# A change to a kernel

A Trainium2 kernel in raw Bass. Each change is traced through the code before it is run; then its result is given, and at the end why.

## The inputs

From the reference program:

~~~python
D_MODEL = 2048
BATCH = 1
SEQ = 256
DEPTH = 1
CHUNK = 64
WINDOW = 128
WINDOW_CHUNKS = WINDOW // CHUNK
ATTN_WIDTH = D_MODEL // 2
ATTN_HEAD_DIM = 64
ATTN_HEADS = ATTN_WIDTH // ATTN_HEAD_DIM
ATTN_KV_HEADS = max(1, ATTN_HEADS // 8)
ATTN_KV_WIDTH = ATTN_KV_HEADS * ATTN_HEAD_DIM
RET_WIDTH = D_MODEL - ATTN_WIDTH
RET_HEADS = 4
RET_HEAD_DIM = RET_WIDTH // RET_HEADS
D_MIX = ATTN_WIDTH + RET_WIDTH
D_FF = ((8 * D_MODEL // 3 + 255) // 256) * 256
ROPE_BASE = 10000.0
EPS = 1e-6
IN_SPLITS = (ATTN_WIDTH, ATTN_KV_WIDTH, ATTN_KV_WIDTH, RET_WIDTH, RET_WIDTH, RET_WIDTH, RET_WIDTH)
D_IN = sum(IN_SPLITS)
kernel_name = 'hybrid_swa_sink_retention_macaron'
_drawn_inputs = setup_inputs
def setup_inputs(seed: int = 0) -> dict:
    key = jax.random.key(seed)
    ks = jax.random.split(key, 16)
    def normal(k, shape, scale):
        return jax.random.normal(k, shape, jnp.float32) * scale
    return {
        'x': normal(ks[0], (BATCH, SEQ, D_MODEL), 1.0),
        'norm_ffn1_w': 1.0 + normal(ks[1], (DEPTH, D_MODEL), 0.02),
        'ffn1_w_gate': normal(ks[2], (DEPTH, D_MODEL, D_FF), D_MODEL ** -0.5),
        'ffn1_w_up': normal(ks[3], (DEPTH, D_MODEL, D_FF), D_MODEL ** -0.5),
        'ffn1_w_down': normal(ks[4], (DEPTH, D_FF, D_MODEL), D_FF ** -0.5),
        'norm_mix_w': 1.0 + normal(ks[5], (DEPTH, D_MODEL), 0.02),
        'w_in': normal(ks[6], (DEPTH, D_MODEL, D_IN), D_MODEL ** -0.5),
        'attn_sinks': normal(ks[7], (DEPTH, ATTN_HEADS), 1.0),
        'ret_gn_w': 1.0 + normal(ks[8], (DEPTH, RET_WIDTH), 0.02),
        'w_out': normal(ks[9], (DEPTH, D_MIX, D_MODEL), D_MIX ** -0.5),
        'norm_ffn2_w': 1.0 + normal(ks[10], (DEPTH, D_MODEL), 0.02),
        'ffn2_w_gate': normal(ks[11], (DEPTH, D_MODEL, D_FF), D_MODEL ** -0.5),
        'ffn2_w_up': normal(ks[12], (DEPTH, D_MODEL, D_FF), D_MODEL ** -0.5),
        'ffn2_w_down': normal(ks[13], (DEPTH, D_FF, D_MODEL), D_FF ** -0.5),
        'norm_final_w': 1.0 + normal(ks[14], (D_MODEL,), 0.02),
    }
def setup_inputs(seed=0):
    import zlib
    import numpy as np
    out = dict(_drawn_inputs(seed))
    spreads = {}
    factors = {'norm_ffn1_w': 5.322,
     'norm_mix_w': 3.399,
     'attn_sinks': 171.817,
     'ret_gn_w': 64.432,
     'norm_ffn2_w': 32.869,
     'norm_final_w': 21.64}
    for name, (base, spread) in spreads.items():
        noise = np.random.default_rng([zlib.crc32(name.encode()), seed]).standard_normal(out[name].shape)
        drawn = base * np.exp(spread * noise) if base else spread * noise
        out[name] = __import__('jax').numpy.asarray(drawn.astype(out[name].dtype))
    for name, factor in factors.items():
        out[name] = (out[name] * factor).astype(out[name].dtype)
    return out
~~~

## The kernel

This version passes the check below. Parts that the changes do not touch are left out, as marked.

~~~python
from contextlib import ExitStack
import numpy as np
import concourse.bass as bass
from concourse import mybir
P = 128
D = 2048
SEQ = 256
T = SEQ // P
KT = D // P
F = 5632
W = 512
NF = F // W
ND = D // W
D_IN = 5376
WI = 448
NI = D_IN // WI
CH = 64
HD = 64
KV = 2
QUAD = 4
NQ = 16 // QUAD
RH = 4
RD = 256
A_K, A_V, R_Q, R_V, R_G = 1024, 1152, 1280, 3328, 4352
# ... lines 25 to 28 left out
G_FFN = [0, 3 * NF + NI + 4]
G_IN = 3 * NF
G_OUT = G_IN + NI
HALVES = 8 * (G_FFN[1] + 3 * NF)
X_FFN = [2, 2 + 4 * NF + 8]
X_OUT = 2 + 4 * NF
FFN1, MIX, FFN2, FINAL = range(4)
# ... lines 36 to 41 left out
def build(nc, x_d, norms_d, g1, u1, d1, w_in, sinks_d, gn_d, w_out, g2, u2, d2, fw_d, ident_d, cos_d, sin_d,
          decay_d, out_d):
    ffn_w = [(g1, u1, d1), (g2, u2, d2)]
    with ExitStack() as ctx:
        def sb(name, shape, dt=F32, stack=ctx):
            return stack.enter_context(nc.sbuf_tensor(name, shape, dt))
        def sem(name):
            return ctx.enter_context(nc.semaphore(name))
        x = sb("x", [P, T, D])
        xT_hi = sb("xT_hi", [P, KT, SEQ], F32R)
        xT_lo = sb("xT_lo", [P, KT, SEQ], F32R)
# ... lines 53 to 55 left out
        proj = sb("proj", [P, T, D_IN])
        attT_hi = sb("attT_hi", [P, KT // 2, SEQ], F32R)
        attT_lo = sb("attT_lo", [P, KT // 2, SEQ], F32R)
        ident = sb("ident", [P, P])
        norms = sb("norms", [P, 3, KT])
        gn_w = sb("gn_w", [P, 8])
        sinks = sb("sinks", [P, NQ * T * QUAD])
        neg_sinks = sb("neg_sinks", [P, NQ * T * QUAD])
        cos = sb("cos", [P, T, RD // 2])
        sin = sb("sin", [P, T, RD // 2])
        decay = sb("decay", [P, RH, 3 * P])
# ... lines 67 to 75 left out
            hT_hi = sb("hT_hi", [P, 4, SEQ], F32R, ffn)
            hT_lo = sb("hT_lo", [P, 4, SEQ], F32R, ffn)
        q_in = sb("q_in", [P, T, QUAD * HD])
# ... lines 79 to 96 left out
        rqT = probs[:].rearrange("p t h c -> p (t h c)")[:, 0:2 * SEQ].rearrange("p (k s) -> p k s", k=2)
        rkT = probs[:].rearrange("p t h c -> p (t h c)")[:, 2 * SEQ:4 * SEQ].rearrange("p (k s) -> p k s", k=2)
        scores = probsT[:, 0, 0:3 * P]
        y_raw = probsT[:, 1, :].rearrange("p (t c) -> p t c", t=T)
        y = att
        stats = sb("stats", [P, RH, T, 6])
        mv = sb("mv", [P, RH, T, 2])
        var_eps = sb("var_eps", [P, RH, T])
        gn_rstd = sb("gn_rstd", [P, RH, T])
        ps = ctx.enter_context(nc.psum_tensor("ps", [P, 8, W], F32))
        B_GATE, B_UP, B_DOWN = 0, 2, 4
        raw_loaded = [sem(f"raw_loaded{s}") for s in range(RAW)]
        x_loaded = [sem(f"x_loaded{n}") for n in range(ND)]
        consts_loaded = sem("consts_loaded")
        mix_consts = sem("mix_consts")
# ... lines 112 to 125 left out
        hT_turned = sem("hT_turned")
        hT_hi_ready = sem("hT_hi_ready")
        hT_lo_ready = sem("hT_lo_ready")
        x_added = sem("x_added")
        proj_ready = sem("proj_ready")
        neg_sinks_ready = sem("neg_sinks_ready")
        k_turned = sem("k_turned")
        kT_ready = sem("kT_ready")
        kT_zeroed = sem("kT_zeroed")
        v_ready = sem("v_ready")
        q_in_ready = sem("q_in_ready")
        kT_in_ready = sem("kT_in_ready")
        v_in_ready = sem("v_in_ready")
        q_turned = sem("q_turned")
# ... lines 140 to 153 left out
        attT_lo_ready = sem("attT_lo_ready")
        rot = sem("rot")
        gate_ready = sem("gate_ready")
        rqk_turned = sem("rqk_turned")
        rqT_ready = sem("rqT_ready")
        rkT_ready = sem("rkT_ready")
        scores_done = sem("scores_done")
        scores_ready = sem("scores_ready")
        ret_done = sem("ret_done")
        stats_done = sem("stats_done")
        mv_ready = sem("mv_ready")
        var_eps_ready = sem("var_eps_ready")
        gn_ready = sem("gn_ready")
        y_raw_ready = sem("y_raw_ready")
        y_ready = sem("y_ready")
        y_turned = sem("y_turned")
        retT_hi_ready = sem("retT_hi_ready")
        retT_lo_ready = sem("retT_lo_ready")
# ... lines 172 to 174 left out
        def f32(ap):
            return ap.bitcast(F32)
# ... lines 177 to 180 left out
        def _(sp):
            def load(g, s, src, width=W):
                if not (isinstance(g, int) and g == 0):
                    sp.wait_ge(lo_ready, 8 * g + 2 * s - 6)
                dst = raw[:, s, :].rearrange("p (k c) -> p k c", k=4)[:, :, 0:width]
# ... lines 186 to 201 stand in the diff
                    g = 3 * i + (G_FFN[f] - 1)
                    load_ffn_in(f, g, i)
                    load_ffn_down(f, g + 2, i - 1)
                load_ffn_down(f, G_FFN[f] + 3 * NF - 1, NF - 1)
            xv = x_d.rearrange("(t p) c -> p t c", p=P)
            sp.dma_start(ident[:], ident_d).then_inc(consts_loaded, 16)
# ... lines 208 to 215 stand in the diff
                    load(b + G_IN, s, rows(w_in, 4 * P * s, b * WI, WI), WI)
            for part in range(2):
                for n in range(ND):
                    for u in range(2):
# ... lines 220 to 223 left out
            for t in range(T):
                for n in range(ND):
                    sp.wait_ge(out_ready, ND * t + n + 1)
# ... lines 227 to 229 left out
        def _(pe):
            def half(g, k, a_hi, a_lo, kt, bank, first, last, width=W):
                pe.wait_ge(lo_ready, 8 * g + (k + 1))
                for j in range(2):
                    for t in range(T):
                        out = ps[:, bank + t, 0:width]
                        xh, xl = (a[:, kt + j, t * P:(t + 1) * P] for a in (a_hi, a_lo))
                        wh, wl = (w[:, k % LEAD, j, 0:width] for w in (w_hi, w_lo))
                        pe.matmul(out, xh, wh, start=first and j == 0, stop=False)
                        pe.matmul(out, xh, wl, start=False, stop=False)
                        mm = pe.matmul(out, xl, wh, start=False, stop=last and j == 1)
                mm.then_inc(half_used, 1)
            def turn(bank, col, src):
                return pe.transpose(ps[0:src.shape[1], bank, col:col + P], src, ident[:])
            def turn_x(norm, n):
# ... lines 245 to 248 left out
                bank = (B_GATE, B_UP, B_DOWN, B_UP)[n]
                if n == 3:
                    pe.wait_ge(xT_lo_ready, 4 * norm + 2)
                elif n == 0 and norm == MIX:
                    pe.wait_ge(silu_done, T * NF)
                elif n == 1 and norm == MIX:
                    pe.wait_ge(h_ready, T * NF)
                elif n == 0 and norm == FFN2:
                    pe.wait_ge(rkT_ready, RH)
                    pe.wait_ge(rqT_ready, RH)
                elif n == 1 and norm == FFN2:
                    pe.wait_ge(retT_lo_ready, RH)
                    pe.wait_ge(y_raw_ready, T * RH)
                for j in range(4):
                    for t in range(T):
# ... lines 264 to 274 stand in the diff
                pe.wait_ge(x_added, 4 * i + (X_FFN[f] - 1))
                for b in range(2):
                    for j in range(2):
                        for t in range(T):
                            mm = turn(B_DOWN + b, j * SEQ + t * P, h[:, t, (2 * b + j) * P:(2 * b + j + 1) * P])
# ... lines 280 to 290 stand in the diff
                if tail and f == 0:
                    turn_x(MIX, 2)
                    turn_x(MIX, 3)
            def ffn(f):
                norm = (FFN1, FFN2)[f]
                wide(norm, G_FFN[f], B_GATE)
# ... lines 297 to 305 stand in the diff
                turn_h(f, NF - 1)
                down(f, G_FFN[f] + 3 * NF - 1, NF - 1, tail=True)
            def logits(quad):
                pe.wait_ge(kT_ready, 3)
                pe.wait_ge(qT_ready, quad)
                pe.wait_ge(kT_in_ready, quad)
                for t in range(T):
                    for hh in range(QUAD):
                        for c in range(2):
                            n = CH if t == 0 and c == 0 else 2 * CH
                            mm = pe.matmul(ps[c * CH:(c + 1) * CH, B_DOWN + 2 + t, hh * P:hh * P + n],
                                           qT[:, t, hh * P + c * CH:hh * P + (c + 1) * CH],
                                           kT[:, t, c, 0:n], start=True, stop=True)
                mm.then_inc(logits_ready, 1)
            def weigh(quad):
                pe.wait_ge(probsT_a, quad)
                pe.wait_ge(probsT_b, quad)
                pe.wait_ge(v_in_ready, quad)
                for t in range(T):
                    for hh in range(QUAD):
                        for c in range(2):
                            col = (t * QUAD + hh) * HD
                            mm = pe.matmul(ps[c * CH:(c + 1) * CH, B_DOWN + 2, col:col + HD],
                                           probsT[:, t, hh * P + c * CH:hh * P + (c + 1) * CH],
                                           v[:, t, c, :], start=True, stop=True)
# ... lines 331 to 362 stand in the diff
                                        mm = turn(B_DOWN + 3, k2 * SEQ + t * P, att[:, t, k2 * P:(k2 + 1) * P])
                                mm.then_inc(att_turned, 1)
                with pe.Fori(0, 2) as i:
                    pair(i)
                pe.wait_ge(proj_ready, 2 + 3)
                for g in range(KV):
                    for t in range(T):
                        mm = turn(B_DOWN, (g * T + t) * P, proj[:, t, A_K + g * HD:A_K + (g + 1) * HD])
                mm.then_inc(k_turned, 1)
                pe.wait_ge(kT_ready, 3)
                with pe.Fori(1, NQ + 1) as quad:
                    pair(quad + 1, quad)
            def retention_start(hd):
                pe.wait_ge(rot, 6 * (hd + 1))
                pe.wait_ge(proj_ready, 2 + NI)
                if hd:
                    pe.wait_ge(rqT_ready, hd)
                    pe.wait_ge(rkT_ready, hd)
                for qk in range(2):
                    for dt in range(2):
                        for t in range(T):
                            c0 = R_Q + qk * RH * RD + hd * RD + dt * P
                            mm = turn(B_GATE + qk, dt * SEQ + t * P, proj[:, t, c0:c0 + P])
                mm.then_inc(rqk_turned, 1)
            def retention_scores(hd):
# ... lines 388 to 391 left out
                for m in range(T):
                    for dt in range(2):
                        mm = pe.matmul(ps[:, B_UP, 2 * P * m:2 * P * m + SEQ - m * P], rkT[:, dt, m * P:(m + 1) * P],
                                       rqT[:, dt, m * P:SEQ], start=dt == 0, stop=dt == 1)
                mm.then_inc(scores_done, 1)
            def retention_out(hd):
                pe.wait_ge(scores_ready, hd + 1)
                if hd:
                    pe.wait_ge(y_raw_ready, T * hd)
                for t in range(T):
                    for m in range(t + 1):
                        c0 = 2 * P * m + (t - m) * P
                        mm = pe.matmul(ps[:, B_UP + 1, t * RD:(t + 1) * RD], scores[:, c0:c0 + P],
                                       proj[:, m, R_V + hd * RD:R_V + (hd + 1) * RD], start=m == 0, stop=m == t)
                mm.then_inc(ret_done, 1)
            def retention_turn(hd):
                pe.wait_ge(y_ready, hd + 1)
                for k2 in range(2):
# ... lines 410 to 442 stand in the diff
            def split(g, k, first=False):
                g, k = g + k // 8, k % 8
                s = k // 2
                if not first:
                    act.wait_ge(half_used, 8 * g + (k + 1 - LEAD))
                if k % 2 == 0:
                    act.wait_ge(raw_loaded[s], 16 * g + 16)
                dst = w_hi[:, k % LEAD, :, :].rearrange("p k c -> p (k c)")
                act.activation(dst, raw[:, s, (k % 2) * HALF:(k % 2 + 1) * HALF], ACT.Copy).then_inc(hi_ready, 1)
            def position(g, k):
                if not (isinstance(g, int) and 8 * g + k + LEAD >= HALVES):
                    split(g, k + LEAD)
            def xT(norm, n):
                act.wait_ge(xT_turned, 4 * norm + n + 1)
                bank = (B_GATE, B_UP, B_DOWN, B_UP)[n]
                for j in range(4):
                    kt = 4 * n + j
                    a = act.activation(xT_hi[:, kt, :], ps[:, bank + j // 2, (j % 2) * SEQ:(j % 2 + 1) * SEQ],
                                       ACT.Copy, scale=norms[:, norm, kt:kt + 1])
                a.then_inc(xT_hi_ready, 1)
            def squares(norm, n):
                if norm == FFN1:
                    act.wait_ge(x_loaded[n], 16)
                else:
                    act.wait_ge(x_added, {MIX: X_FFN[0] + 4 * (NF - 1), FFN2: X_OUT + 4,
                                          FINAL: X_FFN[1] + 4 * (NF - 1)}[norm] + n + 1)
                for t in range(T):
                    c = T * (4 * norm + n) + t
                    if c >= T:
                        act.wait_ge(sq_ready, c - T + 1)
                    act.activation(junk[:, t, :], x[:, t, n * W:(n + 1) * W], ACT.Square,
                                   accum_out=sq[:, norm, t, n:n + 1]).then_inc(sq_ready, 1)
            def silu(f, g, i):
                act.wait_ge(half_used, 8 * g + 8)
                for t in range(T):
                    if not (isinstance(i, int) and f == 0):
                        act.wait_ge(h_ready, 2 * i + (22 * f + t - 1))
                    act.activation(sg[:, t, :], ps[:, B_GATE + t, :], ACT.Silu,
                                   scale=rstd[:, (FFN1, FFN2)[f], t:t + 1]).then_inc(silu_done, 1)
            def hT(f, i):
                for b in range(2):
                    act.wait_ge(hT_turned, 2 * i + (22 * f + b + 1))
                    act.activation(hT_hi[:, 2 * b:2 * b + 2, :].rearrange("p k s -> p (k s)"), ps[:, B_DOWN + b, :],
                                   ACT.Copy).then_inc(hT_hi_ready, 1)
            def ffn(f):
# ... lines 488 to 493 stand in the diff
                with act.Fori(1, NF) as i:
# ... lines 495 to 501 stand in the diff
                g = g0 + 3 * NF - 1
                hT(f, NF - 1)
                for k in range(8):
                    position(g, k)
                    if f == 0:
                        if k in (3, 5):
                            xT(MIX, (k - 3) // 2)
                            squares(MIX, (k - 3) // 2)
# ... lines 510 to 516 left out
            def proj_out(b, bank):
                act.wait_ge(half_used, 8 * b + (8 * G_IN + 8))
                for t in range(T):
                    a = act.activation(proj[:, t, bass.ds(b * WI, WI)], ps[:, bank + t, 0:WI], ACT.Copy,
                                       scale=rstd[:, MIX, t:t + 1])
                a.then_inc(proj_ready, 1)
            def in_pair(i, j=None):
                for k in range(16):
                    position(2 * i + G_IN, k)
                    if k == 7:
                        proj_out(2 * i, B_GATE)
                    if k == 15:
# ... lines 529 to 540 stand in the diff
                                c = t * QUAD + hh
                                a = act.activation(probs[:, t, hh, :], ps[:, B_DOWN + 2 + t, hh * P:(hh + 1) * P],
                                                   ACT.Exp, bias=neg_m[:, c:c + 1], scale=HD ** -0.5,
                                                   accum_out=den[:, c:c + 1])
# ... lines 545 to 604 stand in the diff
            def split(g, k):
                g, k = g + k // 8, k % 8
                dve.wait_ge(hi_ready, 8 * g + (k + 1))
                flat = "p k c -> p (k c)"
                dve.tensor_tensor(w_lo[:, k % LEAD, :, :].rearrange(flat),
                                  raw[:, k // 2, (k % 2) * HALF:(k % 2 + 1) * HALF],
                                  f32(w_hi[:, k % LEAD, :, :].rearrange(flat)), ALU.subtract).then_inc(lo_ready, 1)
            def position(g, k):
                if not (isinstance(g, int) and 8 * g + k + LEAD >= HALVES):
                    split(g, k + LEAD)
            def xT(norm, n):
                dve.wait_ge(xT_hi_ready, 4 * norm + n + 1)
                bank = (B_GATE, B_UP, B_DOWN, B_UP)[n]
                for j in range(4):
                    kt = 4 * n + j
                    a = dve.scalar_tensor_tensor(out=xT_lo[:, kt, :],
                                                 in0=ps[:, bank + j // 2, (j % 2) * SEQ:(j % 2 + 1) * SEQ],
                                                 scalar=norms[:, norm, kt:kt + 1], in1=f32(xT_hi[:, kt, :]),
                                                 op0=ALU.mult, op1=ALU.subtract)
                a.then_inc(xT_lo_ready, 1)
            def mean_square(norm):
                dve.wait_ge(sq_ready, T * (4 * norm + 4))
                dve.tensor_reduce(ms[:, norm, :], sq[:, norm, :, :], AX.X, ALU.add).then_inc(ms_added, 1)
                dve.wait_ge(ms_added, norm + 1)
                dve.tensor_scalar(ms_eps[:, norm, :], ms[:, norm, :], 1.0 / D, EPS, ALU.mult,
                                  ALU.add).then_inc(ms_ready, 1)
            def gated(f, g, i):
                dve.wait_ge(half_used, 8 * g + 16)
                for t in range(T):
                    dve.wait_ge(silu_done, 2 * i + (22 * f + t + 1))
                    if not (isinstance(i, int) and f == 0) and t == 0:
                        dve.wait_ge(hT_turned, 2 * i + 22 * f)
                    dve.scalar_tensor_tensor(out=h[:, t, :], in0=ps[:, B_UP + t, :],
                                             scalar=rstd[:, (FFN1, FFN2)[f], t:t + 1], in1=sg[:, t, :],
                                             op0=ALU.mult, op1=ALU.mult).then_inc(h_ready, 1)
            def hT(f, i):
                for b in range(2):
                    dve.wait_ge(hT_hi_ready, 2 * i + (22 * f + b + 1))
                    dve.tensor_tensor(hT_lo[:, 2 * b:2 * b + 2, :].rearrange("p k s -> p (k s)"),
                                      ps[:, B_DOWN + b, :],
                                      f32(hT_hi[:, 2 * b:2 * b + 2, :].rearrange("p k s -> p (k s)")),
                                      ALU.subtract).then_inc(hT_lo_ready, 1)
            def add(g, k, n, scale):
                dve.wait_ge(half_used, 8 * g + (k + 1))
                for t in range(T):
                    xb = x[:, t, n * W:(n + 1) * W]
                    a = dve.scalar_tensor_tensor(out=xb, in0=ps[:, B_DOWN + 2 * (n % 2) + t, :], scalar=scale,
                                                 in1=xb, op0=ALU.mult, op1=ALU.add)
                a.then_inc(x_added, 1)
            def ffn(f):
# ... lines 655 to 660 stand in the diff
                with dve.Fori(1, NF) as i:
# ... lines 662 to 668 stand in the diff
                        if k >= 16 and k % 2:
                            add(g, k, (k - 16) // 2, 0.5)
# ... lines 671 to 679 stand in the diff
                        xT(MIX, 2)
                        xT(MIX, 3)
                        mean_square(MIX)
            def in_pair(i, j=None):
                for k in range(16):
# ... lines 685 to 691 stand in the diff
                        dve.wait_ge(soft, 4 * j + 1)
                        dve.tensor_reduce(lmax[:], ps[:, B_DOWN + 2:B_DOWN + 4, :].rearrange(
                            "p t (h c) -> p (t h) c", h=QUAD), AX.X, ALU.max).then_inc(soft, 1)
                        dve.wait_ge(soft, 4 * j + 2)
                        dve.scalar_tensor_tensor(out=neg_m[:], in0=lmax[:], scalar=-HD ** -0.5,
                                                 in1=neg_sinks[:, bass.ds(8 * j, 8)], op0=ALU.mult,
                                                 op1=ALU.min).then_inc(neg_m_ready, 1)
# ... lines 699 to 719 stand in the diff
                                          f32(attT_hi[:, bass.ds(2 * j, 2), :]),
# ... lines 721 to 734 stand in the diff
            dve.wait_ge(kT_zeroed, 1)
            turned = ps[0:HD, B_DOWN, :].rearrange("p (g t c) -> p g t c", g=KV, t=T)
            dve.tensor_copy(kT_all[:, :, :, 1, :], turned).then_inc(kT_ready, 1)
            dve.tensor_copy(kT_all[:, :, :, 0, 0:CH], turned[:, :, :, 0:CH]).then_inc(kT_ready, 1)
            dve.tensor_copy(kT_all[:, :, 1, 0, CH:2 * CH], turned[:, :, 0, CH:2 * CH]).then_inc(kT_ready, 1)
# ... lines 740 to 789 stand in the diff
            dve.wait_ge(fw_loaded, 16)
            for t in range(T):
                for n in range(ND):
                    xb = x[:, t, n * W:(n + 1) * W]
                    dve.scalar_tensor_tensor(out=xb, in0=xb, scalar=rstd[:, FINAL, t:t + 1],
                                             in1=proj[:, 0, n * W:(n + 1) * W], op0=ALU.mult,
                                             op1=ALU.mult).then_inc(out_ready, 1)
# ... lines 797 to 878 left out
            "decay": tiles.transpose(1, 0, 2).astype(np.float32)}
# ... lines 880 to 907 left out
~~~

## The check

Each version is built for the chip and then run in the instruction-level simulator with its race detector on. The run must end, and the outputs must be finite and agree with the reference within bounds. A version can fail by a data race, a semaphore race, a deadlock, NaN or inf, wrong values, a read of memory that it has not written, or a refusal by the build. The simulator fills memory that was never written with NaN and refuses most reads of bytes that still belong to an earlier tile.

## Change 1, to the kernel above

~~~diff
--- before.py
+++ after.py
@@ -186,16 +186,20 @@
                 sp.dma_start(dst, src).then_inc(raw_loaded[s], 16)
             def rows(w, r0, c0, width=W):
                 return w[bass.ds(r0, 4 * P), bass.ds(c0, width)].rearrange("(k p) c -> p k c", p=P)
-            def load_ffn_in(f, g, i):
+            def load_ffn_in(f, g, i, loaded=0):
                 for part in range(2):
                     for s in range(4):
-                        load(g + part, s, rows(ffn_w[f][part], 4 * P * s, i * W))
+                        if 4 * part + s >= loaded:
+                            load(g + part, s, rows(ffn_w[f][part], 4 * P * s, i * W))
             def load_ffn_down(f, g, i):
                 for s in range(4):
                     load(g, s, rows(ffn_w[f][2], i * W, s * W))
             def load_ffn(f):
-                load_ffn_in(f, G_FFN[f], 0)
-                if f == 1:
+                load_ffn_in(f, G_FFN[f], 0, 2 * (f == 0))
+                if f == 0:
+                    for t, t_d in ((sinks, sinks_d), (gn_w, gn_d), (cos, cos_d), (sin, sin_d), (decay, decay_d)):
+                        sp.dma_start(t[:], t_d).then_inc(mix_consts, 16)
+                else:
                     sp.wait_ge(retT_lo_ready, RH)
                     sp.dma_start(proj[:, 0, 0:D], fw_d.partition_broadcast(P)).then_inc(fw_loaded, 16)
                 with sp.Fori(1, NF) as i:
@@ -208,8 +212,8 @@
             sp.dma_start(norms[:], norms_d).then_inc(consts_loaded, 16)
             for n in range(ND):
                 sp.dma_start(x[:, :, n * W:(n + 1) * W], xv[:, :, n * W:(n + 1) * W]).then_inc(x_loaded[n], 16)
-            for t, t_d in ((sinks, sinks_d), (gn_w, gn_d), (cos, cos_d), (sin, sin_d), (decay, decay_d)):
-                sp.dma_start(t[:], t_d).then_inc(mix_consts, 16)
+                if n < 2:
+                    load(0, n, rows(g1, 4 * P * n, 0))
             load_ffn(0)
             with sp.Fori(0, NI) as b:
                 for s in range(4):
@@ -264,11 +268,15 @@
                         kt = 4 * n + j
                         mm = turn(bank + j // 2, (j % 2) * SEQ + t * P, x[:, t, kt * P:(kt + 1) * P])
                 mm.then_inc(xT_turned, 1)
-            def wide(norm, g, bank, width=W):
+            def wide(norm, g, bank, width=W, h_of=None):
                 for k in range(8):
                     if norm is not None and k % 2 == 0:
                         pe.wait_ge(xT_lo_ready, 4 * norm + k // 2 + 1)
                     half(g, k, xT_hi, xT_lo, 2 * k, bank, k == 0, k == 7, width)
+                    if norm is not None and bank == B_GATE and k in (1, 3):
+                        turn_x(norm, (k + 3) // 2)
+                    if h_of is not None and k == 1:
+                        turn_h(*h_of)
             def turn_h(f, i):
                 c = 11 * f + i
                 pe.wait_ge(h_ready, 2 * c + 2)
@@ -280,11 +288,12 @@
                     mm.then_inc(hT_turned, 1)
             def down(f, g, i, tail=False):
                 c = 11 * f + i
-                pe.wait_ge(hT_lo_ready, 2 * c + 2)
                 for n in range(ND):
                     if n > 0:
                         pe.wait_ge(x_added, 4 * i + (X_FFN[f] + n - 1))
                     for u in range(2):
+                        if n == 0:
+                            pe.wait_ge(hT_lo_ready, 2 * c + (u + 1))
                         half(g, 2 * n + u, hT_hi, hT_lo, 2 * u, B_DOWN + 2 * (n % 2), u == 0, u == 1)
                     if tail and f == 0 and n in (1, 2):
                         turn_x(MIX, n - 1)
@@ -297,9 +306,8 @@
                 wide(norm, G_FFN[f] + 1, B_UP)
                 with pe.Fori(1, NF) as i:
                     g = 3 * i + (G_FFN[f] - 1)
-                    turn_h(f, i - 1)
                     pe.wait_ge(silu_done, 2 * i + 22 * f)
-                    wide(None, g, B_GATE)
+                    wide(None, g, B_GATE, h_of=(f, i - 1))
                     pe.wait_ge(h_ready, 2 * i + 22 * f)
                     wide(None, g + 1, B_UP)
                     down(f, g + 2, i - 1)
@@ -331,32 +339,32 @@
                 mm.then_inc(pv_done, 1)
             def in_projection():
                 def pair(i, quad=None):
-                    if quad is not None:
-                        pe.wait_ge(kT_ready, 3)
-                        pe.wait_ge(q_in_ready, quad)
-                        for t in range(T):
-                            for hh in range(QUAD):
-                                mm = turn(B_DOWN + t, hh * P, q_in[:, t, hh * HD:(hh + 1) * HD])
-                        mm.then_inc(q_turned, 1)
                     for e in range(2):
                         pe.wait_ge(proj_ready, 2 * i + (e + 1))
                         for k in range(8):
                             if quad is None and k % 2 == 0:
                                 pe.wait_ge(xT_lo_ready, 4 * MIX + k // 2 + 1)
-                            if quad is not None and (e, k) == (0, 1):
+                            if quad is not None and (e, k) == (0, 3):
                                 pe.wait_ge(attT_lo_ready, quad)
                             half(2 * i + (G_IN + e), k, xT_hi, xT_lo, 2 * k, B_GATE + 2 * e, k == 0, k == 7, WI)
                             if quad is not None and (e, k) == (0, 1):
+                                pe.wait_ge(kT_ready, 3)
+                                pe.wait_ge(q_in_ready, quad)
+                                for t in range(T):
+                                    for hh in range(QUAD):
+                                        mm = turn(B_DOWN + t, hh * P, q_in[:, t, hh * HD:(hh + 1) * HD])
+                                mm.then_inc(q_turned, 1)
+                            if quad is not None and (e, k) == (0, 3):
                                 logits(quad)
-                            if quad is not None and (e, k) == (0, 6):
+                            if quad is not None and (e, k) == (1, 0):
                                 pe.wait_ge(probs_ready, quad)
                                 for t in range(T):
                                     for hh in range(QUAD):
                                         mm = turn(B_DOWN + t, hh * P, probs[:, t, hh, :])
                                 mm.then_inc(probs_turned, 1)
-                            if quad is not None and (e, k) == (1, 1):
+                            if quad is not None and (e, k) == (1, 2):
                                 weigh(quad)
-                            if quad is not None and (e, k) == (1, 4):
+                            if quad is not None and (e, k) == (1, 5):
                                 pe.wait_ge(att_ready, quad)
                                 for k2 in range(2):
                                     for t in range(T):
@@ -410,33 +418,37 @@
                     for t in range(T):
                         mm = turn(B_UP, k2 * SEQ + t * P, y[:, t, k2 * P:(k2 + 1) * P])
                 mm.then_inc(y_turned, 1)
-            for n in range(ND):
-                if n == 0:
-                    pe.wait_ge(consts_loaded, 32)
-                turn_x(FFN1, n)
+            pe.wait_ge(consts_loaded, 32)
+            turn_x(FFN1, 0)
+            turn_x(FFN1, 1)
             ffn(0)
             in_projection()
-            pe.wait_ge(attT_lo_ready, 1 + NQ)
-            for n in range(ND):
-                retention_start(n)
-                if n >= 2:
-                    pe.wait_ge(x_added, X_OUT + n - 1)
-                for k in range(4):
-                    half(G_OUT, 4 * n + k, attT_hi, attT_lo, 2 * k, B_DOWN + 2 * (n % 2), k == 0, k == 3)
+            retention_start(0)
+            for q in range(32):
+                n, k = q // 4 % ND, q % 4
+                if q < 16:
+                    if n == 0:
+                        pe.wait_ge(attT_lo_ready, 1 + k + 1)
+                    if n >= 2 and k == 0:
+                        pe.wait_ge(x_added, X_OUT + n - 1)
+                    half(G_OUT, q, attT_hi, attT_lo, 2 * k, B_DOWN + 2 * (n % 2), k == 0, k == 3)
+                else:
+                    if n == 0:
+                        pe.wait_ge(retT_lo_ready, k + 1)
                     if k == 0:
+                        pe.wait_ge(x_added, X_OUT + 4 + n - 1)
+                    half(G_OUT, q, xT_hi, xT_lo, 8 + 2 * k, B_DOWN + 2 * (n % 2), k == 0, k == 3)
+                if q < 16:
+                    if k == 1:
                         retention_scores(n)
-                    if k == 1:
+                    if k == 2:
                         retention_out(n)
-                retention_turn(n)
-            pe.wait_ge(retT_lo_ready, RH)
-            for n in range(ND):
-                pe.wait_ge(x_added, X_OUT + 4 + n - 1)
-                for k in range(4):
-                    half(G_OUT + 2, 4 * n + k, xT_hi, xT_lo, 8 + 2 * k, B_DOWN + 2 * (n % 2), k == 0, k == 3)
-                    if k == 1 and n in (1, 2):
-                        turn_x(FFN2, n - 1)
-            turn_x(FFN2, 2)
-            turn_x(FFN2, 3)
+                    if k == 3 and n < 3:
+                        retention_start(n + 1)
+                if q % 4 == 0 and 4 <= q <= 16:
+                    retention_turn(q // 4 - 1)
+                if q in (22, 26):
+                    turn_x(FFN2, (q - 22) // 4)
             ffn(1)
         @block.scalar
         def _(act):
@@ -488,6 +500,10 @@
                 g0 = G_FFN[f]
                 for k in range(16):
                     position(g0, k)
+                    if k in (1, 3):
+                        xT((FFN1, FFN2)[f], (k + 3) // 2)
+                    if k in (2, 3, 4, 5) and (f == 0 or k > 3):
+                        squares((FFN1, FFN2)[f], k - 2)
                     if k == 7:
                         act.wait_ge(rstd_ready, (FFN1, FFN2)[f] + 1)
                         silu(f, g0, 0)
@@ -495,7 +511,7 @@
                     g = 3 * i + (g0 - 1)
                     for k in range(24):
                         position(g, k)
-                        if k == 0:
+                        if k == 1:
                             hT(f, i - 1)
                         if k == 7:
                             silu(f, g, i)
@@ -529,12 +545,12 @@
                         proj_out(2 * i + 1, B_UP)
                     if j is None:
                         continue
-                    if k == 0:
+                    if k == 1:
                         act.wait_ge(q_turned, j + 1)
                         act.activation(qT.rearrange("p t c -> p (t c)"),
                                        ps[0:HD, B_DOWN:B_DOWN + 2, :].rearrange("p t c -> p (t c)"),
                                        ACT.Copy).then_inc(qT_ready, 1)
-                    if k == 2:
+                    if k == 4:
                         act.wait_ge(neg_m_ready, j + 1)
                         for t in range(T):
                             for hh in range(QUAD):
@@ -545,60 +561,55 @@
                         a.then_inc(probs_ready, 1)
                         act.wait_ge(sink_m_ready, j + 1)
                         act.activation(sink_e[:], sink_m[:], ACT.Exp).then_inc(sink_e_ready, 1)
-                    if k == 6:
+                    if k == 8:
                         act.wait_ge(probs_turned, j + 1)
                         act.activation(probsT[:, 0, :], ps[:, B_DOWN, :], ACT.Copy).then_inc(probsT_a, 1)
-                    if k == 12:
+                    if k == 13:
                         act.wait_ge(att_turned, j + 1)
                         act.activation(attT_hi[:, bass.ds(2 * j, 2), :], ps[:, B_DOWN + 3, :].rearrange(
                             "p (k s) -> p k s", k=2), ACT.Copy).then_inc(attT_hi_ready, 1)
             act.wait_ge(consts_loaded, 32)
-            for n in range(ND):
+            act.sem_inc(proj_ready, 2)
+            for n in range(2):
                 xT(FFN1, n)
-                squares(FFN1, n)
-                split(0, n, first=True)
+                split(0, 2 * n, first=True)
+                split(0, 2 * n + 1, first=True)
             ffn(0)
-            act.sem_inc(proj_ready, 2)
             act.wait_ge(rstd_ready, MIX + 1)
             with act.Fori(0, 2) as i:
                 in_pair(i)
             with act.Fori(0, NQ) as j:
                 in_pair(j + 2, j)
-            for n in range(ND):
-                for k in range(4):
-                    position(G_OUT, 4 * n + k)
-                    if k == 0:
-                        act.wait_ge(rqk_turned, n + 1)
-                        act.activation(rqT.rearrange("p k s -> p (k s)"), ps[:, B_GATE, :],
-                                       ACT.Copy).then_inc(rqT_ready, 1)
-                        gate = proj[:, :, R_G + n * RD:R_G + (n + 1) * RD]
-                        if n == 0:
-                            act.wait_ge(proj_ready, 2 + NI)
-                        act.activation(gate, gate, ACT.Silu).then_inc(gate_ready, 1)
-                    if k == 2:
-                        act.wait_ge(gn_ready, n + 1)
-                        act.wait_ge(y_raw_ready, T * (n + 1))
-                        if n:
-                            act.wait_ge(y_turned, n)
-                        for t in range(T):
-                            a = act.activation(y[:, t, :], y_raw[:, t, :], ACT.Copy, scale=gn_rstd[:, n, t:t + 1])
-                        a.then_inc(y_ready, 1)
-                    if k == 3:
-                        act.wait_ge(y_turned, n + 1)
-                        for k2 in range(2):
-                            a = act.activation(xT_hi[:, 8 + 2 * n + k2, :], ps[:, B_UP, k2 * SEQ:(k2 + 1) * SEQ],
-                                               ACT.Copy, scale=gn_w[:, 2 * n + k2:2 * n + k2 + 1])
-                        a.then_inc(retT_hi_ready, 1)
-            for k in range(16):
-                position(G_OUT + 2, k)
-                if k in (6, 10):
-                    xT(FFN2, (k - 6) // 4)
-                    squares(FFN2, (k - 6) // 4)
-                if k == 15:
-                    for n in (2, 3):
-                        xT(FFN2, n)
-                    for n in (2, 3):
-                        squares(FFN2, n)
+            for q in range(32):
+                position(G_OUT, q)
+                if q == 0 or q in (3, 7, 11):
+                    hd = (q + 1) // 4
+                    act.wait_ge(rqk_turned, hd + 1)
+                    act.activation(rqT.rearrange("p k s -> p (k s)"), ps[:, B_GATE, :],
+                                   ACT.Copy).then_inc(rqT_ready, 1)
+                    gate = proj[:, :, R_G + hd * RD:R_G + (hd + 1) * RD]
+                    if hd == 0:
+                        act.wait_ge(proj_ready, 2 + NI)
+                    act.activation(gate, gate, ACT.Silu).then_inc(gate_ready, 1)
+                if q % 4 == 3 and q < 16:
+                    hd = q // 4
+                    act.wait_ge(gn_ready, hd + 1)
+                    act.wait_ge(y_raw_ready, T * (hd + 1))
+                    if hd:
+                        act.wait_ge(y_turned, hd)
+                    for t in range(T):
+                        a = act.activation(y[:, t, :], y_raw[:, t, :], ACT.Copy, scale=gn_rstd[:, hd, t:t + 1])
+                    a.then_inc(y_ready, 1)
+                if q % 4 == 0 and 4 <= q <= 16:
+                    hd = q // 4 - 1
+                    act.wait_ge(y_turned, hd + 1)
+                    for k2 in range(2):
+                        a = act.activation(xT_hi[:, 8 + 2 * hd + k2, :], ps[:, B_UP, k2 * SEQ:(k2 + 1) * SEQ],
+                                           ACT.Copy, scale=gn_w[:, 2 * hd + k2:2 * hd + k2 + 1])
+                    a.then_inc(retT_hi_ready, 1)
+                if q in (22, 26):
+                    xT(FFN2, (q - 22) // 4)
+                    squares(FFN2, (q - 22) // 4)
             ffn(1)
         @block.vector
         def _(dve):
@@ -655,6 +666,10 @@
                 g0 = G_FFN[f]
                 for k in range(16):
                     position(g0, k)
+                    if k in (1, 3):
+                        xT((FFN1, FFN2)[f], (k + 3) // 2)
+                    if k == 5:
+                        mean_square((FFN1, FFN2)[f])
                     if k == 15:
                         dve.wait_ge(rstd_ready, (FFN1, FFN2)[f] + 1)
                         gated(f, g0, 0)
@@ -662,7 +677,7 @@
                     g = 3 * i + (g0 - 1)
                     for k in range(24):
                         position(g, k)
-                        if k == 0:
+                        if k == 1:
                             hT(f, i - 1)
                         if k == 15:
                             gated(f, g, i)
@@ -671,9 +686,12 @@
                 g = g0 + 3 * NF - 1
                 hT(f, NF - 1)
                 for k in range(8):
-                    position(g, k)
+                    if k < 7:
+                        position(g, k)
                     if k % 2:
                         add(g, k, k // 2, 0.5)
+                    if k == 7:
+                        position(g, k)
                     if f == 0 and k in (3, 5):
                         xT(MIX, (k - 3) // 2)
                     if f == 0 and k == 7:
@@ -685,7 +703,7 @@
                     position(2 * i + G_IN, k)
                     if j is None:
                         continue
-                    if k == 1:
+                    if k == 3:
                         dve.wait_ge(logits_ready, j + 1)
                         first = ps[0:CH, B_DOWN + 2, :].rearrange("p (h c) -> p h c", h=QUAD)
                         dve.memset(first[:, :, CH:2 * CH], -3.0e38).then_inc(soft, 1)
@@ -699,21 +717,21 @@
                         dve.wait_ge(neg_m_ready, j + 1)
                         dve.tensor_tensor(sink_m[:], sinks[:, bass.ds(8 * j, 8)], neg_m[:],
                                           ALU.add).then_inc(sink_m_ready, 1)
-                    if k == 6:
+                    if k == 8:
                         dve.wait_ge(sink_e_ready, j + 1)
                         dve.tensor_tensor(den2[:], den[:], sink_e[:], ALU.add).then_inc(soft, 1)
                         dve.wait_ge(soft, 4 * j + 3)
                         dve.reciprocal(rden[:], den2[:]).then_inc(soft, 1)
                         dve.wait_ge(probs_turned, j + 1)
                         dve.tensor_copy(probsT[:, 1, :], ps[:, B_DOWN + 1, :]).then_inc(probsT_b, 1)
-                    if k == 9:
+                    if k == 10:
                         dve.wait_ge(pv_done, j + 1)
                         dve.wait_ge(soft, 4 * j + 4)
                         dve.tensor_tensor(att[:].rearrange("p t (h d) -> p (t h) d", h=QUAD),
                                           ps[:, B_DOWN + 2, :].rearrange("p (h d) -> p h d", d=HD),
                                           rden[:].unsqueeze(2).to_broadcast([P, T * QUAD, HD]),
                                           ALU.mult).then_inc(att_ready, 1)
-                    if k == 12:
+                    if k == 13:
                         dve.wait_ge(attT_hi_ready, j + 1)
                         dve.tensor_tensor(attT_lo[:, bass.ds(2 * j, 2), :],
                                           ps[:, B_DOWN + 3, :].rearrange("p (k s) -> p k s", k=2),
@@ -721,14 +739,14 @@
                                           ALU.subtract).then_inc(attT_lo_ready, 1)
             dve.sem_inc(x_added, X_FFN[0])
             dve.sem_inc(attT_lo_ready, 1)
+            dve.wait_ge(consts_loaded, 32)
+            for n in range(2):
+                xT(FFN1, n)
+                split(0, 2 * n)
+                split(0, 2 * n + 1)
+            ffn(0)
             dve.wait_ge(mix_consts, 16 * 5)
             dve.tensor_scalar(neg_sinks[:], sinks[:], -1.0, None, ALU.mult).then_inc(neg_sinks_ready, 1)
-            dve.wait_ge(consts_loaded, 32)
-            for n in range(ND):
-                xT(FFN1, n)
-                split(0, n)
-            mean_square(FFN1)
-            ffn(0)
             with dve.Fori(0, 2) as i:
                 in_pair(i)
             dve.wait_ge(k_turned, 1)
@@ -740,50 +758,46 @@
             dve.wait_ge(neg_sinks_ready, 1)
             with dve.Fori(0, NQ) as j:
                 in_pair(j + 2, j)
-            for n in range(ND):
-                for k in range(4):
-                    position(G_OUT, 4 * n + k)
-                    if k == 0:
-                        dve.wait_ge(rqk_turned, n + 1)
-                        dve.tensor_copy(rkT.rearrange("p k s -> p (k s)"),
-                                        ps[:, B_GATE + 1, :]).then_inc(rkT_ready, 1)
-                        dve.wait_ge(scores_done, n + 1)
-                        dve.tensor_tensor(scores, ps[:, B_UP, 0:3 * P], decay[:, n, :],
-                                          ALU.mult).then_inc(scores_ready, 1)
-                    if k == 1:
-                        dve.wait_ge(ret_done, n + 1)
-                        for t in range(T):
-                            dve.bn_stats(stats[:, n, t, :], ps[:, B_UP + 1, t * RD:(t + 1) * RD]).then_inc(stats_done, 1)
-                        for t in range(T):
-                            dve.wait_ge(stats_done, T * n + t + 1)
-                            dve.bn_aggr(mv[:, n, t, :], stats[:, n, t, :]).then_inc(mv_ready, 1)
-                        dve.wait_ge(gate_ready, n + 1)
-                        dve.wait_ge(mv_ready, T * (n + 1))
-                        if n:
-                            dve.wait_ge(y_ready, n)
-                        for t in range(T):
-                            dve.scalar_tensor_tensor(out=y_raw[:, t, :], in0=ps[:, B_UP + 1, t * RD:(t + 1) * RD],
-                                                     scalar=mv[:, n, t, 0:1],
-                                                     in1=proj[:, t, R_G + n * RD:R_G + (n + 1) * RD],
-                                                     op0=ALU.subtract, op1=ALU.mult).then_inc(y_raw_ready, 1)
-                    if k == 3:
-                        dve.wait_ge(retT_hi_ready, n + 1)
-                        for k2 in range(2):
-                            a = dve.scalar_tensor_tensor(
-                                out=xT_lo[:, 8 + 2 * n + k2, :], in0=ps[:, B_UP, k2 * SEQ:(k2 + 1) * SEQ],
-                                scalar=gn_w[:, 2 * n + k2:2 * n + k2 + 1], in1=f32(xT_hi[:, 8 + 2 * n + k2, :]),
-                                op0=ALU.mult, op1=ALU.subtract)
-                        a.then_inc(retT_lo_ready, 1)
-                        add(G_OUT, 4 * n + 3, n, 1.0)
-            for k in range(16):
-                position(G_OUT + 2, k)
-                if k % 4 == 3:
-                    add(G_OUT + 2, k, k // 4, 1.0)
-                if k in (6, 10):
-                    xT(FFN2, (k - 6) // 4)
-            xT(FFN2, 2)
-            xT(FFN2, 3)
-            mean_square(FFN2)
+            for q in range(32):
+                position(G_OUT, q)
+                if q % 4 == 3:
+                    add(G_OUT, q, q // 4 % ND, 1.0)
+                if q == 0 or q in (3, 7, 11):
+                    hd = (q + 1) // 4
+                    dve.wait_ge(rqk_turned, hd + 1)
+                    dve.tensor_copy(rkT.rearrange("p k s -> p (k s)"), ps[:, B_GATE + 1, :]).then_inc(rkT_ready, 1)
+                if q % 4 == 1 and q < 16:
+                    hd = q // 4
+                    dve.wait_ge(scores_done, hd + 1)
+                    dve.tensor_tensor(scores, ps[:, B_UP, 0:3 * P], decay[:, hd, :], ALU.mult).then_inc(scores_ready, 1)
+                if q % 4 == 2 and q < 16:
+                    hd = q // 4
+                    dve.wait_ge(ret_done, hd + 1)
+                    for t in range(T):
+                        dve.bn_stats(stats[:, hd, t, :], ps[:, B_UP + 1, t * RD:(t + 1) * RD]).then_inc(stats_done, 1)
+                    for t in range(T):
+                        dve.wait_ge(stats_done, T * hd + t + 1)
+                        dve.bn_aggr(mv[:, hd, t, :], stats[:, hd, t, :]).then_inc(mv_ready, 1)
+                    dve.wait_ge(gate_ready, hd + 1)
+                    dve.wait_ge(mv_ready, T * (hd + 1))
+                    if hd:
+                        dve.wait_ge(y_ready, hd)
+                    for t in range(T):
+                        dve.scalar_tensor_tensor(out=y_raw[:, t, :], in0=ps[:, B_UP + 1, t * RD:(t + 1) * RD],
+                                                 scalar=mv[:, hd, t, 0:1],
+                                                 in1=proj[:, t, R_G + hd * RD:R_G + (hd + 1) * RD],
+                                                 op0=ALU.subtract, op1=ALU.mult).then_inc(y_raw_ready, 1)
+                if q % 4 == 0 and 4 <= q <= 16:
+                    hd = q // 4 - 1
+                    dve.wait_ge(retT_hi_ready, hd + 1)
+                    for k2 in range(2):
+                        a = dve.scalar_tensor_tensor(
+                            out=xT_lo[:, 8 + 2 * hd + k2, :], in0=ps[:, B_UP, k2 * SEQ:(k2 + 1) * SEQ],
+                            scalar=gn_w[:, 2 * hd + k2:2 * hd + k2 + 1], in1=f32(xT_hi[:, 8 + 2 * hd + k2, :]),
+                            op0=ALU.mult, op1=ALU.subtract)
+                    a.then_inc(retT_lo_ready, 1)
+                if q in (22, 26):
+                    xT(FFN2, (q - 22) // 4)
             ffn(1)
             mean_square(FINAL)
             dve.wait_ge(rstd_ready, FINAL + 1)
~~~

### Trace

1. The hunks, in order.
   - SP: `load_ffn_in` gains `loaded`. Two g1 loads move between the x loads, and the mix constant DMAs move after the first FFN loads.
   - PE: `wide` gains `turn_x` at k = 1, 3 and `turn_h` at k = 1. `down` waits per half on `hT_lo_ready`. The quad positions in `pair` shift by about two halves. The G_OUT section becomes one q loop of 32.
   - ACT and DVE: xT, squares and mean_square move into `ffn`, hT goes to k = 1, the attention positions shift, and the G_OUT loops are rewritten. `sem_inc(proj_ready, 2)` moves, and in DVE `ffn` the last position follows the last add.

2. The SP loads. The new line is `load(0, n, rows(g1, 4 * P * n, 0))`, where `rows(w, r0, c0, width=W)` gives c0 = 0. The old call used `rows(ffn_w[f][part], 4 * P * s, i * W)` with i = 0, so the slices agree. `load_ffn_in(f, G_FFN[f], 0, 2 * (f == 0))` skips s = 0, 1 of part 0. For g = 0 `load` waits on nothing. Part 1 waits `lo_ready >= 8 + 2s - 6`, so s = 0 needs 2, which is the two halves of slot 0. The mix constants now follow part 1 on SP. Part 1, s = 3 needs lo_ready 8, so DVE must reach split 7 without `mix_consts`. The `mix_consts` wait now stands after `ffn(0)` on DVE, so no cycle forms. The consumers of `sinks`, `gn_w` and `decay` on DVE and ACT come after that wait, or after semaphores from DVE.

3. The start of FFN1. LEAD is on an omitted line. The old prologue split n = 0..3 with `first=True`, and `position` splits k + LEAD, so LEAD = 4. New ACT: xT(0), split 0, 1, xT(1), split 2, 3, which also gives 4. Split(0,0) waits `raw_loaded[0] >= 16`, and k = 2 waits slot 1. Both slots are loaded early. Split k = 1 and k = 3 inherit their wait from the previous split on ACT.

4. PE in `wide(FFN1, 0, B_GATE)`. k = 0 waits `xT_lo_ready >= 1`, k = 2 waits 2. After k = 1 comes `turn_x(2)` into B_DOWN (banks 4, 5), after k = 3 `turn_x(3)` into B_UP (2, 3), with the wait `xT_lo_ready >= 4*norm + 2`. k = 4 waits 3, k = 6 waits 4. ACT after position(0,1), that is split 5 (needing half_used 2), runs xT(2); position k = 3 is split 7 (half_used 4), then xT(3). DVE mirrors. Split 4 on ACT needs half_used 1, and PE halves 0 and 1 need lo_ready 1 and 2. PE does not wait for xT(2) until half 4; half 4 needs lo_ready 5 from split 4, which stands earlier in DVE. No cycle. Bank 2, 3 use by `wide(.., B_UP)` follows k = 6's wait on xT_lo_ready 4, so turn 3 has been read.

5. squares order. `squares` chains `sq_ready` with c = T(4 norm + n) + t. For f = 0, k = 2, 3, 4, 5 give n = 0..3. For f = 1, k = 4, 5 give n = 2, 3, with 0, 1 in the q loop at 22, 26. DVE `mean_square` at k = 5 needs sq_ready 8. ACT's squares(3) follows ACT position 5, split 9, which needs half_used 6. Half 6 (index 5) needs lo_ready 6, produced at DVE position 1. raw slot 0 of g = 1 needs lo_ready 2, closed. `rstd_ready` is produced on an omitted engine (probably gpsimd, from ms_ready); ACT waits for it at k = 7. DVE's position 6 onward follows mean_square, which does not wait for rstd. ACT squares(3) needs for f = 1 `x_added >= X_OUT + 4 + 4`, all adds of the second half of G_OUT. The last comes at DVE q = 31, after position(G_OUT, 31), before ffn(1). This closes.

6. Does ACT's `squares` of FFN2 at q = 22 fit? n = 0 needs X_OUT + 5, from add at q = 19. n = 1 at q = 26 needs q = 23's add. PE turns at 22 and 26 carry waits on omitted lines; the x_added values are presumably the same.

7. `turn_x(FFN2, 0)` writes B_GATE (0, 1) after `rkT_ready`, `rqT_ready >= RH`, both from q = 11, earlier on all engines. `turn_x(FFN2, 1)` writes banks 2, 3 after retT_lo_ready 4 and y_raw_ready 8. `turn_x(FFN2, 2)` writes banks 4, 5 at k = 1 of `wide(FFN2)`. Those banks hold the n = 2 output of G_OUT+3. Its add is x_added X_OUT + 7, and PE waits `X_OUT + 4 + n - 1` at n = 3, k = 0, that is X_OUT + 6, which covers n = 1 only. The turn for n = 2 reads x block 2, so it must wait for x_added X_OUT + 7 on the omitted lines 245 to 248, just as the old code did after its loop. That is the same bank's release. `turn_x(FFN2, 3)` likewise waits for the add of n = 3, and its banks 2, 3 are covered by the xT_lo_ready wait.

8. MIX turns stay in `down`: n = 1, 2 then 2, 3. `wide(None, ...)` skips turn_x, so only `ffn`'s opening gets it. The B_UP opening call has a norm, but `bank == B_GATE` excludes it.

9. `turn_h` inside `wide(h_of=(f, i-1))` at k = 1. It writes B_DOWN banks 4, 5 after `x_added >= 4i + X_FFN - 1` (i its own argument) and h_ready. ACT hT at k = 1 follows position 1 (half_used from k = 1 at most of this g). PE's later half 2, 3 need splits already made. `gated` at k = 15 waits hT_turned 2i + 22f, satisfied. `down` waits hT_lo_ready 2c + 1 for u = 0, 2c + 2 for u = 1. hT_hi is overwritten by hT of the next trip on ACT: it waits hT_turned, and PE turns after the earlier `down`, in order. Writing banks 4, 5 for the first `turn_h`, after turn_x(2) was read, is covered by xT_lo_ready 4 at k = 6 of the opening.

10. DVE `ffn` tail: at k = 7 position comes after add. Split 11 into the next stage needs hi_ready only; ACT's position 7 waits half_used of half 7, k + 1 - LEAD. The add waits half 7, which PE issues with lo_ready 8, produced at position 3. No cycle.

11. The attention pair. q turns after (0,1); ACT copies qT at k = 1; logits after (0,3) wait qT_ready. Logits write banks 6, 7 after attT_lo_ready quad, whose seed is 1. (0,3) waits for attT of the previous quad, whose last bank-7 reader is DVE k = 13. Turns of q write banks 4, 5, earlier holding probs turns: read before weigh, whose probsT_a and probsT_b waits PE has passed. DVE logits work is at k = 3; ACT exp at k = 4; probs turn after half 8; ACT probsT at k = 8, DVE at k = 8; weigh after half 10; DVE at k = 10; att turn after half 13; ACT and DVE at k = 13. Lookahead: at DVE k = 3 split 7 is done, so PE reaches half 3 and logits. ACT k = 4 makes split 8 before exp; PE half 8 needs lo_ready for index 8, made at DVE k = 4, and DVE's k = 3 only needs logits. At DVE k = 8 `sink_e_ready` is from ACT k = 4. At k = 10, split 14 is done and PE half 10 precedes weigh. At k = 13, PE half 13 precedes the turn. proj_out at ACT k = 7 waits half 8 of g; PE's (1,0) waits proj_ready 2i + 2, the previous trip's k = 15. No cycle.

12. Does q_in for the quad arrive? q_in_ready and the copies are on omitted gpsimd lines; PE reading later is only a delay. logits reads qT before the next q turn overwrites it: ACT writes qT on q_turned, which PE signals after logits of the preceding quad.

13. `sem_inc(proj_ready, 2)` before `ffn(0)`: PE's first pair waits proj_ready 1, 2, meant for seeds, and bank reuse. Waits on proj_ready after ffn hold banks 0 to 3, guarded otherwise. At PE e = 0, bank 0 was last holding xT(MIX, 0), read per xT_lo_ready; k = 0 waits only xT_lo 4*MIX + 1. e = 1 writes banks 2, 3 after k = 6 waited for 4. Bank 1 is covered by xT(0). Closed. Other engines on proj_ready wait beyond 2.

14. The retention loop. `retention_start(0)` waits proj_ready 2 + NI = 14 and rot 6, and needs banks 0, 1. Its `rqT` lies in `probs`, and `scores` in probsT. ACT writes rqT at q = 0 on rqk_turned, after PE's probs turn. DVE writes rkT likewise.

15. PE q = 0..3 wait attT_lo_ready k + 2. Bank 4 at q = 0: the last user is the quad-4 probs turn, read before weigh. Bank 6, 7 at n = 1, q = 4: att_turned in bank 7 read by attT_lo_ready 5, which q = 3 waited. retention_scores(0) after q = 1 writes B_UP bank 2, last read by proj_out, covered by proj_ready 14; retention_out after q = 2 writes bank 3. DVE multiplies at q = 1 and runs stats at q = 2.

16. `retention_start(1)` after q = 3 waits rqT_ready 1, rot 12; it writes banks 0, 1 whose copies are done. ACT q = 3 overwrites rqT for hd 1 on rqk_turned 2, which PE signals after scores(0). In ACT at q = 3, the rqT copy and gate precede y(0), which needs gn_ready. From ACT, DVE y_raw at q = 2 needs gate_ready 1 only. DVE q = 3 has add(q = 3) needing half 3, then rkT. PE half 3 needs only attT and lo_ready. Closed.

17. `retention_turn(0)` after q = 4 waits y_ready 1 and writes bank 2, cols 0 to 511. scores(0) were read by DVE, ordered through y. ACT q = 4 reads y_turned 1, DVE q = 4 retT_hi_ready 1. Then PE `retention_scores(1)` after q = 5 rewrites bank 2, whose readers are ACT xT_hi at q = 4 and DVE xT_lo at q = 4. Its waits are on lines 388 to 391, and formerly the same hazard stood: turn(n-1), then start(n), scores(n), with retT_lo_ready in the natural place. In addition DVE q = 5's split comes after q = 4's retT write; half 5 needs lo_ready 6, made at DVE q = 1, which is no cover. The deciding wait is left out.

18. ACT overwrites xT_hi[8..15] while in-projection reads finished, by proj_ready 14. y = att is written at q = 3: att was turned earlier. y(1) at q = 7 waits y_turned 1. y_raw(1) waits y_ready 1. scores(1) into probsT at DVE q = 5: retention_out(0) read it, ret_done 1 was waited at q = 2. The second half q = 16..31: q = 16 waits `retT_lo_ready >= 1`, and `retention_turn(3)` follows half 16. q = 17, 18, 19 wait 2, 3, 4. DVE split 20 and then retT at q = 16, before add at 19. Half 16's bank 4 wait is X_OUT + 3, covering n = 2's add. SP's w_out order is left out but `part, n, u` matches 4n + k.

19. Forecast. The semaphore counts, splits (32 halves, positions through G_OUT + 4) and bank reuses close. The riskiest new access is `retention_scores(n)` rewriting bank 2 behind `retention_turn(n-1)`, whose wait sits in left-out lines placed as before; next is `turn_x(norm, 2)` into banks 4 and 5, closed by its wait for the x block added from them. A pass is the likelier outcome.

Verdict before the run: it passes the check (chance of passing: 73 in 100).

### Result

The version failed with a data race.

~~~text
PsumBankConflict: PSUM bank conflict (core 0): PE WRITE(ps) and the earlier Activation READ(ps) both use PSUM bank 5, partitions 0-31, and nothing orders them: the earlier instruction is Activation instruction #328 and engine PE is only synchronized with Activation instructions through #327.
Prior Instruction I-3429 : ACT Activation wait:S[hT_turned]>=22 out=[dt.float32r@hT_hi_set+512:[[1024, 128], [1, 512]]] in=[dt.float32@ps_set+2560:[[4096, 128], [1, 512]], 0, 1, 0] func=ActivationFunctionType.Copy  update:S[hT_hi_ready]++1
Current Instruction I-1082 :  PE Matmult out=[dt.float32@ps_set+2560:[[4096, 128], [1, 512]]] in=[dt.float32r@w_hi_set:[[4096, 128], [1, 512]], dt.float32r@hT_hi_set+128:[[1024, 128], [1, 128]]] start_tensor_calc=True stop_tensor_calc=False tile_size=(128, 128) tile_position=(0, 0) 
~~~

## Trying a fix

The message pairs a PE matmul at `ps` offset 2560, bank 5 (512 words a bank), with the ACT copy that waits `hT_turned` >= 22. That is `hT(0, 10)` with b = 1, in the tail, reading `B_DOWN + 1`. PE is ordered only through ACT #327, the b = 0 copy. The change lets half u = 0 of `down` start at `hT_lo_ready` 2c + 1. One half loops over both t, so it writes banks 4 and 5, while the b = 1 readers finish only at 2c + 2. In the `Fori` trips DVE runs `hT` at k = 1, before splits that `wide` waits for; in the tail the early halves were split beforehand, so nothing orders them. The first half has to wait for 2c + 2; the same line serves both FFNs.

~~~diff
--- before.py
+++ after.py
@@ -294,5 +294,5 @@
                     for u in range(2):
                         if n == 0:
-                            pe.wait_ge(hT_lo_ready, 2 * c + (u + 1))
+                            pe.wait_ge(hT_lo_ready, 2 * c + 2)
                         half(g, 2 * n + u, hT_hi, hT_lo, 2 * u, B_DOWN + 2 * (n % 2), u == 0, u == 1)
                     if tail and f == 0 and n in (1, 2):
~~~

Count 2c + 2 comes from the DVE subtraction for b = 1, which itself waits for the ACT copy, so both readers of bank 5 precede the first half. No cycle arises: in the tail DVE and ACT run `hT` before any position, needing only `turn_h`. The other printed bank reuses recount as closed. What remains is a second fault in the rewritten retention or attention part, where `retention_scores` and `turn_x` rest on left-out waits. Chance of passing: 83 in 100.

The patched version passed the check.

The pass confirms the missing order between `hT`'s b = 1 readers and the first half of `down`, on the simulator only, since the patched version was not run on a chip. It cures the fault at its place and serves both FFNs. It gives up the change's staggered wait: in the tail, half u = 0 no longer starts beside the b = 1 copies, and the wait repeated at u = 1 is idle. No second fault appeared.

## Why change 1 failed

The waits that PE has passed before a matmul must cover the other engines' earlier accesses to the PSUM bank and quadrants it writes, as well as the operand it reads; the wait directly in front need not do this alone, as the loop trips show. The Trainium skill's PSUM page gives the ground: two engines on one bank and quadrant at once collide. Before the change, the full `hT_lo_ready` wait did both jobs. The matmul could also overwrite transposes still unread, so the values on a chip could be wrong as well (not run).

The trace in hindsight. Step 9 stopped short: "`down` waits hT_lo_ready 2c + 1 for u = 0, 2c + 2 for u = 1." The waits are stated correctly, but it never asked what the old 2c + 2 protected in the banks that the matmul writes, and it did not treat the tail apart from the loop trips. Step 10 looked at the tail for a cycle, not for bank reuse. The printed code shows what was missed: `hT` reads `ps[:, B_DOWN + b, :]`, while `half` writes `bank + t` for both t even at u = 0. Step 19's claim that bank reuses close is therefore false. Step 17's open question about `retention_scores` names no fault that the message shows; the patched version leaves those lines untouched and passes.

To carry over. When a single wait is split so that a matmul starts on half of its operand, check also what the full wait guarded in the PSUM banks it writes: here both t banks are written at u = 0. Check the loop's tail apart from its trips.
